# A change to a kernel

A Trainium2 kernel in Tile for eight cores. Each change is traced through the code before it is run; then its result is given, and at the end why.

## The inputs

From the reference program:

~~~python
D_MODEL = 2048
BATCH = 1
SEQ = 256
DEPTH = 2
CHUNK = 64
Q_BLOCK = 128
N_MIXERS = 2
N_ATTN_LAYERS = (DEPTH + 1) // 2
N_GDN_LAYERS = DEPTH // 2
RMS_EPS = 1e-6
DIFF_HEADS = D_MODEL // 256
DIFF_HEAD_DIM = 128
DIFF_QK_DIM = 2 * DIFF_HEADS * DIFF_HEAD_DIM
DIFF_V_DIM = DIFF_HEADS * 2 * DIFF_HEAD_DIM
LAMBDA_STD = 0.1
GDN_HEAD_DIM = 128
GDN_QK_HEADS = D_MODEL // 128
GDN_V_HEADS = 2 * GDN_QK_HEADS
GDN_REPEAT = GDN_V_HEADS // GDN_QK_HEADS
GDN_KEY_DIM = GDN_QK_HEADS * GDN_HEAD_DIM
GDN_VALUE_DIM = GDN_V_HEADS * GDN_HEAD_DIM
GDN_CONV = 4
GDN_IN_DIM = 2 * GDN_KEY_DIM + 2 * GDN_VALUE_DIM + 2 * GDN_V_HEADS
D_FF = ((8 * D_MODEL // 3 + 127) // 128) * 128
FFN_CONV = 3
kernel_name = 'hybrid_diffattn_gdn_convffn'
~~~

The reference program's inputs, by name, type and shape, before any split over the cores:

~~~text
x: bfloat16 [1, 256, 2048]
mixer_norm: bfloat16 [2, 2048]
ffn_norm: bfloat16 [2, 2048]
diff_w_qkv: bfloat16 [1, 2048, 6144]
diff_q_norm: bfloat16 [1, 128]
diff_k_norm: bfloat16 [1, 128]
diff_lambda_q1: bfloat16 [1, 128]
diff_lambda_k1: bfloat16 [1, 128]
diff_lambda_q2: bfloat16 [1, 128]
diff_lambda_k2: bfloat16 [1, 128]
diff_subln: bfloat16 [1, 256]
diff_w_o: bfloat16 [1, 2048, 2048]
gdn_w_in: bfloat16 [1, 2048, 12352]
gdn_conv_w: bfloat16 [1, 4, 8192]
gdn_A_log: bfloat16 [1, 32]
gdn_dt_bias: bfloat16 [1, 32]
gdn_norm: bfloat16 [1, 128]
gdn_w_out: bfloat16 [1, 4096, 2048]
ffn_w_up: bfloat16 [2, 2048, 11008]
ffn_conv_w: bfloat16 [2, 3, 11008]
ffn_conv_b: bfloat16 [2, 11008]
ffn_w_down: bfloat16 [2, 5504, 2048]
~~~

## The kernel

This version passes the check below. Parts that the changes do not touch are left out, as marked.

~~~python
import numpy as np
import ml_dtypes
from concourse import mybir
import concourse.bass as bass
A = mybir.AluOpType
F = mybir.ActivationFunctionType
BF = mybir.dt.bfloat16
FH = mybir.dt.float16
FP = mybir.dt.float32
X_ = mybir.AxisListType.X
AXES = ("core_a", "core_b", "hbm")
def input_shard_spec():
    return {
        "diff_w_o": (None, None, AXES),
        "ffn_w_down": (None, None, AXES),
        "gdn_w_out": (None, None, AXES),
        "ffn_norm": (None, AXES),
    }
def _consts():
    j = np.arange(128)[:, None]
    i = np.arange(128)[None, :]
    us = (j < i).astype(np.float32)
# ... lines 23 to 36 left out
def kernel(tc, ins, outs):
    nc = tc.nc
    V, S, T, P = nc.vector, nc.scalar, nc.tensor, nc.gpsimd
    GRP = [list(range(8))]
# ... lines 41 to 50 left out
    def nosync(a, b):
        tc.add_manual_dep(a.ins, b.ins.name,
                          mybir.DependencyInfo(mybir.DependencyClass.NoSync, mybir.DependencyReason.DATA), reason="order")
    def table(name):
        p = S.preload_act_table_set(name)
        for u in tab["users"]:
            nosync(p, u)
        tab["pre"], tab["users"] = p, []
    def tact(*a, **k):
        i = S.activation(*a, **k)
        nosync(i, tab["pre"])
        tab["users"].append(i)
        return i
    def wdma(o, i):
        d = nc.sync.dma_start(out=o, in_=i)
        if gate[0] is not None:
            tc.add_manual_dep(d.ins, gate[0].ins.name,
                              mybir.DependencyInfo(mybir.DependencyClass.Sync, mybir.DependencyReason.DATA),
                              reason="gate")
    with tc.sbuf_pool(name="sb", bufs=1) as pool, tc.psum_pool(name="pp", bufs=1) as pp:
        def sb(name, shape, dt=BF):
            return pool.tile(shape, dt, name=name)
        def mmb(name, shape=(128, 512), dt=FP):
            return pp.tile(list(shape), dt, name=name, tag="mm", bufs=6)
        def smb(name, shape=(128, 512), dt=FP):
            return pp.tile(list(shape), dt, name=name, tag="sm", bufs=2)
# ... lines 77 to 79 left out
        WZ = sb("WZ", [128, 16, 512])
        UP = sb("UP", [128, 16, 1392])
        DN = sb("DN", [128, 6, 8, 256])
        BIG = sb("BIG", [128, 6, 8, 256])
        XT = sb("XT", [128, 2, 8, 256])
        wqkv = B1[:].rearrange("p (k c) -> p k c", k=16)
        xnat = B3[:, 0:4096].rearrange("p (t c) -> p t c", t=2)
        h0 = B3[:, 4096:8192].bitcast(FH).rearrange("p (k t) -> p k t", k=16)
        cb = sb("cb", [128, 7 * 128])
        cf = sb("cf", [128, 3 * 128], FP)
        bias = sb("bias", [128, 384])
        identb, us, ui, m32, m32t, o64t, o128t = [cb[:, i * 128:(i + 1) * 128] for i in range(7)]
        identf, utri, onesf = [cf[:, i * 128:(i + 1) * 128] for i in range(3)]
        identh = sb("identh", [128, 128], FH)
        onesb = sb("onesb", [128, 2])
# ... lines 95 to 104 left out
        V0 = sb("V0", [16, 128])
        V1 = sb("V1", [15, 128])
        V2 = B2[0:16, 5120:5824]
        V3 = B2[0:4, 4096:5120]
# ... lines 109 to 116 left out
        for n in (1, 0, 2):
            for kg in range(4):
                ks = slice(kg * 4, kg * 4 + 4)
                wdma(wqkv[:, ks, n * 256:(n + 1) * 256], dq[:, ks, bass.ds(pid * 256 + n * 2048, 256)])
        nc.scalar.dma_start(out=V1[0:2, :], in_=rows(ins["diff_subln"][0]))
        nc.scalar.dma_start(out=V1[2:3, :], in_=ins["diff_q_norm"][:, :])
        nc.scalar.dma_start(out=V1[3:4, :], in_=ins["diff_k_norm"][:, :])
        nc.scalar.dma_start(out=bias[:], in_=biasd[bass.ds(pida, 1), :, :].rearrange("a p c -> (a p) c"))
        for n, nm in enumerate(("q1", "k1", "q2", "k2")):
            nc.gpsimd.dma_start(out=V1[4 + n:5 + n, :], in_=ins["diff_lambda_" + nm][:, :])
        nc.gpsimd.dma_start(out=V1[8:12, :], in_=ins["ffn_norm"].rearrange("l (j p) -> (l j) p", p=128))
        nc.gpsimd.dma_start(out=V1[12:14, :], in_=rows(ins["mixer_norm"][1, bass.ds(pidp * 256, 256)]))
        nc.gpsimd.dma_start(out=V1[14:15, :], in_=ins["gdn_norm"][:, :])
        nc.gpsimd.dma_start(out=cf[:], in_=cfd[:, :])
        nc.gpsimd.dma_start(out=cb[:, 128:896], in_=cbd[:, 128:896])
# ... lines 132 to 139 left out
            wdma(V3[:, 512:1024], ins["gdn_conv_w"][0][:, bass.ds(pid * 512 + 4096, 512)])
        wo = B2[:, 0:4096].rearrange("p (k c) -> p k c", k=16)
        wo_d = ins["diff_w_o"][0].rearrange("(k p) c -> p k c", p=128)
        for kg in range(2):
            wdma(wo[:, kg * 8:kg * 8 + 8, :], wo_d[:, kg * 8:kg * 8 + 8, :])
        def load_up(l, parts=((0, 0), (0, 1), (0, 2), (0, 3), (0, 4), (1, 0), (1, 1), (1, 2), (1, 3), (1, 4))):
            d = ins["ffn_w_up"][l].rearrange("(r j p) c -> j p r c", p=128, j=2)
            u = UP[:].rearrange("p (r j) c -> j p r c", j=2)
            for j, rg in parts:
                if rg == 4:
                    wdma(u[j][:, :, 688:752], d[j][:, :, bass.ds(pid * 688 + 6128, 64)])
                    continue
                rs = slice(rg * 2, rg * 2 + 2)
                wdma(u[j][:, rs, 0:688], d[j][:, rs, bass.ds(pid * 688, 688)])
                wdma(u[j][:, rs, 752:1392], d[j][:, rs, bass.ds(pid * 688 + 5504, 640)])
        def load_dn(l, pieces=(0, 1, 5, 2, 3, 4)):
            d = ins["ffn_w_down"][l].rearrange("(r q) c -> r q c", q=688)
            for t in pieces:
                if t == 5:
                    wdma(DN[16:64, 5, :, :], d[:, 640:688, :].rearrange("r p c -> p r c"))
                    continue
                for rg in range(2):
                    rs = slice(rg * 4, rg * 4 + 4)
                    wdma(DN[:, t, rs, :], d[rs, t * 128:(t + 1) * 128, :].rearrange("r p c -> p r c"))
        load_up(0, ((0, 0), (0, 1), (0, 2), (0, 3), (0, 4), (1, 0)))
        V.tensor_copy(identh[:], identb)
        C0 = sb("C0", [128, 16], FP)
        C1 = sb("C1", [128, 15], FP)
        ps = smb("psV0", (128, 512), BF)
        T.transpose(ps[:, 0:16], V0[:], identb[0:16, 0:16])
        V.tensor_copy(C0[:], ps[:, 0:16])
        msx = sb("msx", [128, 2], FP)
        junkb = BIG[:, 5].rearrange("p r c -> p (r c)")
        junk = sb("junk", [128, 256])
        dnf = DN[:, 2:6].rearrange("p a r c -> p (a r c)")
        dno = [0]
        def dsb(shape, dt=BF):
            n = int(np.prod(shape)) * (2 if dt == FP else 1)
            v = dnf[:, dno[0]:dno[0] + n]
            dno[0] += n
            if dt != BF:
                v = v.bitcast(dt)
            return v
        for k in range(16):
            pt = mmb("pt%d" % k, (128, 256), BF)
            for t in range(2):
                T.transpose(pt[:, t * 128:(t + 1) * 128], xnat[:, t, k * 128:(k + 1) * 128], identb)
            if k % 2 == 0:
                V.tensor_scalar(h0[:, k, :], pt[:], C0[:, k:k + 1], None, op0=A.mult)
            else:
                last_ev = S.activation(h0[:, k, :], pt[:], F.Copy, scale=C0[:, k:k + 1])
        for t in range(2):
            nosync(S.activation(junkb, xnat[:, t, :], F.Square, accum_out=msx[:, t:t + 1]), last_ev)
        mx = sb("mx", [128, 2], FP)
        V.tensor_scalar(mx[:], msx[:], 1.0 / 2048, 1e-6, op0=A.mult, op1=A.add)
# ... lines 195 to 197 left out
        V.tensor_scalar(emx[:], mx[:], 1e-6, None, op0=A.mult)
        tact(lx[:], mx[:], F.Ln)
        tact(rsx[:], lx[:], F.Exp, scale=-0.5)
        ssq = sb("ssq", [128, 2, 4], FP)
        rq = sb("rq", [128, 2, 4], FP)
        vt = dsb([512]).rearrange("p (a b) -> p a b", a=2)
        qn = dsb([1024], FH).rearrange("p (a b c) -> p a b c", a=2, b=4)
        qT = dsb([1024], FH).rearrange("p (a b) -> p a b", a=4)
        qgain = sb("qgain", [128, 1], FP)
        pqkv = {}
        for n in (1, 0, 2):
            pq = mmb("pq%d" % n)
            pqkv[n] = pq
            for k in range(16):
                for t in range(2):
                    T.matmul(pq[:, t * 256:(t + 1) * 256], h0[:, k, t * 128:(t + 1) * 128],
                             wqkv[:, k, n * 256:(n + 1) * 256], start=(k == 0 and t == 0), stop=(k == 15),
                             skip_group_check=True)
            if n == 1:
                ps = smb("psV1", (128, 512), BF)
                T.transpose(ps[:, 0:15], V1[:], identb[0:15, 0:15])
                V.tensor_copy(C1[:], ps[:, 0:15])
                V.tensor_scalar(qgain[:], C1[:, 2:3], 128.0 ** -0.5, None, op0=A.mult)
                lamp = sb("lamp", [128, 2], FP)
                V.tensor_tensor(lamp[:, 0:1], C1[:, 4:5], C1[:, 5:6], op=A.mult)
                V.tensor_tensor(lamp[:, 1:2], C1[:, 6:7], C1[:, 7:8], op=A.mult)
            if n == 2:
                psl = smb("psl")
                T.matmul(psl[:, 0:2], onesf, lamp[:], start=True, stop=True)
                continue
            for t in range(2):
                for m in range(2):
                    S.activation(junk[:, 0:128], pq[:, t * 256 + m * 128:t * 256 + (m + 1) * 128], F.Square,
                                 accum_out=ssq[:, t, n * 2 + m:n * 2 + m + 1])
            rr = rq[:, :, n * 2:n * 2 + 2]
            for t in range(2):
                V.tensor_scalar(rq[:, t, n * 2:n * 2 + 2], ssq[:, t, n * 2:n * 2 + 2], 1.0 / 128, emx[:, t:t + 1],
                                op0=A.mult, op1=A.add)
            tact(rr, rr, F.Ln)
            tact(rr, rr, F.Exp, scale=-0.5)
            for t in range(2):
                for m in range(2):
                    c = n * 2 + m
                    V.tensor_scalar(qn[:, t, c, :], pq[:, t * 256 + m * 128:t * 256 + (m + 1) * 128],
                                    rq[:, t, c:c + 1], None, op0=A.mult)
        for c in (2, 3, 0, 1):
            pt = mmb("ptq%d" % c, (128, 256), FH)
            for t in range(2):
                T.transpose(pt[:, t * 128:(t + 1) * 128], qn[:, t, c, :], identh[:])
            g_ = qgain[:] if c < 2 else C1[:, 3:4]
            if c % 2 == 0:
                V.tensor_scalar(qT[:, c, :], pt[:], g_, None, op0=A.mult)
            else:
                S.activation(qT[:, c, :], pt[:], F.Copy, scale=g_)
        lame = sb("lame", [128, 2], FP)
        tact(lame[:], psl[:, 0:2], F.Exp)
        nlam = sb("nlam", [128, 1], FP)
        V.tensor_tensor(nlam[:], lame[:, 1:2], lame[:, 0:1], op=A.subtract)
# ... lines 256 to 259 left out
        for s in range(2):
            psc = mmb("psc%d" % s)
            T.matmul(psc[:, 0:384], identb, bias[:], start=True, stop=False, skip_group_check=True)
            T.matmul(psc[:, 0:128], qT[:, s, 0:128], qT[:, 2 + s, 0:128], start=False, stop=False, skip_group_check=True)
            T.matmul(psc[:, 128:384], qT[:, s, 128:256], qT[:, 2 + s, 0:256], start=False, stop=True, skip_group_check=True)
            for qb, sl in ((0, slice(0, 128)), (1, slice(128, 384))):
                ix = qb * 2 + s
# ... lines 267 to 274 left out
        for qb, sl in ((0, slice(0, 128)), (1, slice(128, 384))):
            S.activation(pexp[:, 1, sl], pexp[:, 1, sl], F.Copy, scale=rl[:, qb * 2 + 1:qb * 2 + 2])
            lastc = V.scalar_tensor_tensor(aa[:, sl], pexp[:, 0, sl], rl[:, qb * 2:qb * 2 + 1], pexp[:, 1, sl], op0=A.mult, op1=A.add)
        for t in range(2):
            nosync(V.tensor_scalar(vt[:, t, :], pqkv[2][:, t * 256:(t + 1) * 256], rsx[:, t:t + 1], None, op0=A.mult), lastc)
        pat = mmb("pat", (128, 384), BF)
        for n in range(3):
            T.transpose(pat[:, n * 128:(n + 1) * 128], aa[:, n * 128:(n + 1) * 128], identb)
        V.tensor_copy(aT, pat[:])
        po = mmb("po")
# ... lines 285 to 291 left out
        tact(sso[:], sso[:], F.Ln)
        tact(sso[:], sso[:], F.Exp, scale=-0.5)
        on = dsb([512]).rearrange("p (a b) -> p a b", a=2)
        for t in range(2):
            if t == 0:
                V.tensor_scalar(on[:, t, :], po[:, t * 256:(t + 1) * 256], sso[:, t:t + 1], None, op0=A.mult)
            else:
                S.activation(on[:, t, :], po[:, t * 256:(t + 1) * 256], F.Copy, scale=sso[:, t:t + 1])
        oT = sb("oT", [128, 2, 256])
        with tc.collective(replica_groups=GRP, shared_outs=[BIG[:, 0], BIG[:, 1]], sems=2) as cc:
            for j in range(2):
                pt = mmb("pto%d" % j, (128, 256), BF)
                for t in range(2):
                    T.transpose(pt[:, t * 128:(t + 1) * 128], on[:, t, j * 128:(j + 1) * 128], identb)
                V.tensor_scalar(oT[:, j, :], pt[:], C1[:, j:j + 1], 0.8, op0=A.mult, op1=A.mult)
                cc.remote_dma_broadcast_einops(BIG[:, j], oT[:, j, :], remote_sem=cc.sems[j], repeat="R p f -> S p R f")
            for j in range(2):
                cc.wait_inc(cc.sems[j], 16, acquire=[BIG[:, j]])
        V.memset(DN[0:16, 5, :, :], 0.0)
        C2 = sb("C2", [128, 7, 16], FP)
        C3 = sb("C3", [128, 8, 4], FP)
        pc = smb("pc", (128, 512), BF)
        for n in range(7):
            lo = n * 128 if n < 5 else (624 if n == 5 else 560)
            w = 64 if n == 5 else 128
            T.transpose(pc[0:w, n * 16:(n + 1) * 16], V2[:, lo:lo + w], identb[0:16, 0:16])
        V.tensor_copy(C2[:, 0:5, :], pc[:, 0:80].rearrange("p (a b) -> p a b", b=16))
        V.tensor_copy(C2[0:64, 5, :], pc[0:64, 80:96])
        V.tensor_copy(C2[:, 6, :], pc[:, 96:112])
        pc3 = smb("pc3", (128, 512), BF)
        for n in range(8):
            T.transpose(pc3[:, n * 4:(n + 1) * 4], V3[:, n * 128:(n + 1) * 128], identb[0:4, 0:4])
        V.tensor_copy(C3[:], pc3[:, 0:32].rearrange("p (a b) -> p a b", b=4))
        wqk = B3[:].rearrange("p (k c) -> p k c", k=16)
# ... lines 326 to 329 left out
        def load_small():
            with nc.allow_non_contiguous_dma("gates"):
                wdma(wba[:, :, 0:4], win[:, :, bass.ds(pid * 4 + 12288, 4)])
                wdma(wba[:, :, 4:8], win[:, :, bass.ds(pid * 4 + 12320, 4)])
                wdma(adt[:, 0, :], ins["gdn_A_log"][0:1, bass.ds(pid * 4, 4)].partition_broadcast(128))
                wdma(adt[:, 1, :], ins["gdn_dt_bias"][0:1, bass.ds(pid * 4, 4)].partition_broadcast(128))
        def load_qk():
            for kg in range(4):
                ks = slice(kg * 4, kg * 4 + 4)
                for n in range(2):
                    wdma(wqk[:, ks, n * 256:(n + 1) * 256], win[:, ks, bass.ds(pid * 256 + n * 2048, 256)])
        def load_v(kgs=(0, 1, 2, 3)):
            for kg in kgs:
                ks = slice(kg * 4, kg * 4 + 4)
                wdma(wv[:, ks, :], win[:, ks, bass.ds(pid * 512 + 4096, 512)])
        def load_z():
            for kg in range(4):
                ks = slice(kg * 4, kg * 4 + 4)
                wdma(WZ[:, ks, :], win[:, ks, bass.ds(pid * 512 + 8192, 512)])
        def load_wout():
            for kg in range(4):
                wdma(wout[:, kg * 8:kg * 8 + 8, :], wout_d[:, kg * 8:kg * 8 + 8, :])
        def hook_a(i):
            gate[0] = i
            load_up(0, ((1, 1), (1, 2), (1, 3), (1, 4)))
        def hook_up0(i):
            gate[0] = i
            load_dn(0)
            load_small()
        def hook_b(i):
            gate[0] = i
            load_qk()
            load_v((0, 1))
        xo = sb("xo", [128, 2, 256], FP)
        xg = sb("xg", [128, 2, 256])
        xog = sb("xog", [128, 2, 256], FP)
        sq = sb("sq", [128, 2, 256])
        st = sb("st", [128, 2], FP)
        stall = sb("stall", [128, 8, 2], FP)
        stsum = sb("stsum", [128, 2], FP)
        rT = sb("rT", [128, 2], FP)
        rB = sb("rB", [128, 256], FP)
        def mix_down(nm, ktiles, gcol, first, early_a=None, early_b=None, hook=None):
            pst = smb("pst" + nm)
            pms = [mmb("pd%s%d" % (nm, m), (128, 256)) for m in range(2)]
            seen = [0, 0]
            tot = [sum(1 for q in ktiles if q[0] == m) for m in range(2)]
            with tc.collective(replica_groups=GRP, shared_outs=[XT[:, 0], XT[:, 1], stall[:]], sems=3) as cc:
                if first:
                    for m in range(2):
                        for t in range(2):
                            T.matmul(pms[m][:, t * 128:(t + 1) * 128], xown[:, t, m * 128:(m + 1) * 128], identb,
                                     start=(t == 0), stop=False, skip_group_check=True)
                def flush(m):
                    pm = pms[m]
                    if first:
                        V.tensor_scalar(xg[:, m, :], pm[:], gcol[m], None, op0=A.mult)
                    else:
                        V.scalar_tensor_tensor(xg[:, m, :], pm[:], gcol[m], xog[:, m, :], op0=A.mult, op1=A.add)
                    cc.remote_dma_broadcast_einops(XT[:, m], xg[:, m, :], remote_sem=cc.sems[m], repeat="R p f -> S p R f")
                    if first:
                        S.activation(xo[:, m, :], pm[:], F.Copy)
                    else:
                        V.tensor_tensor(xo[:, m, :], pm[:], xo[:, m, :], op=A.add)
                    S.activation(sq[:, m, :], xo[:, m, :], F.Square)
                for (m, w, a, ts_) in ktiles:
                    i_ = T.matmul(pms[m][:, ts_], w[:, m * 128:(m + 1) * 128], a, start=(seen[m] == 0 and not first),
                             stop=(seen[m] == tot[m] - 1), skip_group_check=True)
                    if hook and m == 0 and seen[m] == 0:
                        hook(i_)
                    seen[m] += 1
                    if seen[m] == tot[m]:
                        flush(m)
                cc.wait_inc(cc.sems[0], 16, acquire=[XT[:, 0]])
                if early_a:
                    early_a()
                for m in range(2):
                    for t in range(2):
                        T.matmul(pst[:, t:t + 1], sq[:, m, t * 128:(t + 1) * 128], onesb[:, 0:1],
                                 start=(m == 0 and t == 0), stop=(m == 1 and t == 1), skip_group_check=True)
                V.tensor_copy(st[:], pst[:, 0:2])
                cc.remote_dma_broadcast_einops(stall[:], st[:], remote_sem=cc.sems[2], repeat="R p f -> S p R f")
                if early_b:
                    early_b()
                cc.wait_inc(cc.sems[1], 16, acquire=[XT[:, 1]])
                cc.wait_inc(cc.sems[2], 16, acquire=[stall[:]])
        def next_xog(gcol):
            for m in range(2):
                S.activation(xog[:, m, :], xo[:, m, :], F.Copy, scale=gcol[m])
        def rstd_bcast(nm, hook=None):
            i_ = V.tensor_reduce(stsum[:], stall[:].rearrange("p r t -> p t r"), X_, A.add)
            if hook:
                hook(i_)
            V.tensor_scalar(stsum[:], stsum[:], 1.0 / 2048, 1e-6, op0=A.mult, op1=A.add)
            P.tensor_tensor(rT[:], stsum[:], nhalf[:, 0:2], op=A.pow)
            pr = smb("pr" + nm)
            for t in range(2):
                T.matmul(pr[:, t * 128:(t + 1) * 128], rT[:, t:t + 1].broadcast_to([128, 128]), identf,
                         start=(t == 0), stop=(t == 1), skip_group_check=True)
            S.activation(rB[:], pr[:, 0:256], F.Copy)
        ub = sb("ub", [128, 2, 2, 258], FH)
        tb = sb("tb", [128, 2, 2, 256], FH)
        tc1 = sb("tc1", [128, 2, 2, 256], FH)
        tc0 = sb("tc0", [128, 2, 2, 256], FH)
        V.memset(ub[:, :, :, 0:2], 0.0)
        act = sb("act", [128, 6, 256])
        sil = sb("sil", [128, 2, 256])
        class Up:
            def __init__(self, l, nm):
                self.l, self.nm = l, nm
                self.banks = None
            def run(self, t, j):
                if self.banks is None:
                    self.banks = {}
                if t not in self.banks:
                    self.banks[t] = mmb("up%s%d" % (self.nm, t))
                bank = self.banks[t]
                for r in range(8):
                    k = r * 2 + j
                    for s in range(2 if t < 5 else 1):
                        lh = UP[:, k, s * 752 + t * 128: s * 752 + (t + 1) * 128] if t < 5 else UP[:, k, 624:752]
                        i_ = T.matmul(bank[:, s * 256:(s + 1) * 256], lh, XT[:, j, r, :],
                                      start=(j == 0 and r == 0 and s == 0), stop=(j == 1 and r == 7),
                                      skip_group_check=True)
            def early_a(self):
                self.run(5, 0)
                self.run(0, 0)
            def early_b(self):
                for t in range(1, 4):
                    self.run(t, 0)
            def finish(self, hook=None):
                l = self.l
                order = [0, 1, 5, 2, 3, 4]
                with tc.collective(replica_groups=GRP,
                                   shared_outs=[BIG[:, t] if t < 5 else BIG[0:64, t] for t in range(6)], sems=6) as cc:
                    for n, t in enumerate(order):
                        if n == 4:
                            self.run(4, 0)
                        self.run(t, 1)
                        if n == 0:
                            rstd_bcast(self.nm, hook)
                        self.evac(t, n % 2, cc)
                    for t in order:
                        cc.wait_inc(cc.sems[t], 16, acquire=[BIG[:, t] if t < 5 else BIG[0:64, t]])
            def evac(self, t, z, cc):
                l, bank = self.l, self.banks[t]
                u, a2, a1, a0 = ub[:, z], tb[:, z], tc1[:, z], tc0[:, z]
                if t < 5:
                    V.tensor_tensor(u[:, :, 2:258], bank[:].rearrange("p (s c) -> p s c", s=2),
                                    rB[:].unsqueeze(1).broadcast_to([128, 2, 256]), op=A.mult)
                    for s in (1, 0):
                        col = lambda i: C2[:, t, s * 8 + i:s * 8 + i + 1]
                        S.activation(a2[:, s], u[:, s, 2:258], F.Identity, scale=col(l * 3 + 2), bias=col(6 + l))
                        S.activation(a1[:, s], u[:, s, 1:257], F.Copy, scale=col(l * 3 + 1))
                        V.tensor_scalar(a0[:, s], u[:, s, 0:256], col(l * 3), None, op0=A.mult)
                    V.tensor_tensor(a2, a2, a0, op=A.add)
                    V.tensor_tensor(a2, a2, a1, op=A.add)
                    tact(sil[:, z, :], a2[:, 1], F.Silu)
                    V.tensor_tensor(act[:, t, :], sil[:, z, :], a2[:, 0], op=A.mult)
                    cc.remote_dma_broadcast_einops(BIG[:, t], act[:, t, :], remote_sem=cc.sems[t], repeat="R p f -> S p R f")
                else:
                    V.tensor_tensor(u[:, 0, 2:258], bank[:, 0:256], rB[:], op=A.mult)
                    for s in (1, 0):
                        p_ = slice(s * 64, s * 64 + 64)
                        col = lambda i: C2[p_, 5 + s, s * 8 + i:s * 8 + i + 1]
                        S.activation(a2[p_, 0], u[p_, 0, 2:258], F.Identity, scale=col(l * 3 + 2), bias=col(6 + l))
                        V.tensor_scalar(a1[p_, 0], u[p_, 0, 1:257], col(l * 3 + 1), None, op0=A.mult)
                        V.tensor_scalar(a0[p_, 0], u[p_, 0, 0:256], col(l * 3), None, op0=A.mult)
                    V.tensor_tensor(a2[:, 0], a2[:, 0], a0[:, 0], op=A.add)
                    V.tensor_tensor(a2[:, 0], a2[:, 0], a1[:, 0], op=A.add)
                    tact(sil[0:64, z, :], a2[64:128, 0], F.Silu)
                    V.tensor_tensor(act[0:64, t, :], sil[0:64, z, :], a2[0:64, 0], op=A.mult)
                    cc.remote_dma_broadcast_einops(BIG[0:64, t], act[0:64, t, :], remote_sem=cc.sems[t], repeat="R p f -> S p R f")
        def dn_tiles():
            r_ = []
            for t in (0, 1, 5, 2, 3, 4):
                for r in range(8):
                    sl = slice(0, 128) if t < 5 else slice(0, 64)
                    r_.append((DN[sl, t, r, :], BIG[sl, t, r, :]))
            return r_
        ALL = slice(0, 256)
        def dn_seq():
            ts_ = dn_tiles()
            return [(m, w, a, ALL) for m in range(2) for (w, a) in ts_]
        g1 = [C1[:, 12:13], C1[:, 13:14]]
        g2 = [C1[:, 10:11], C1[:, 11:12]]
        up0 = Up(0, "f0")
        table("silu_and_others")
        mix_down("a", [(m, wo[:, r * 2 + j, :], BIG[:, j, r, :], ALL) for m in range(2) for j in range(2) for r in range(8)],
                 [C1[:, 8:9], C1[:, 9:10]], True, up0.early_a, up0.early_b, hook_a)
        up0.finish(hook_up0)
        next_xog(g1)
        korder = [r * 2 + j for j in range(2) for r in range(8)]
        xk = lambda k: XT[:, k % 2, k // 2, :]
        pair = {}
        def pairmm(nm, w, c0, js):
            if nm not in pair:
                pair[nm] = mmb("pp" + nm)
            pm = pair[nm]
            for j in js:
                for r in range(8):
                    for s_ in range(2):
                        i_ = T.matmul(pm[:, s_ * 256:(s_ + 1) * 256], w[:, r * 2 + j, c0 + s_ * 128:c0 + (s_ + 1) * 128],
                                      XT[:, j, r, :], start=(j == 0 and r == 0 and s_ == 0), stop=(j == 1 and r == 7),
                                      skip_group_check=True)
            return i_
        mix_down("b", dn_seq(), g1, False,
                 lambda: pairmm("k", wqk, 256, [0]), lambda: pairmm("q", wqk, 0, [0]), hook_b)
        pg = smb("pg")
        for n, k in enumerate(korder):
            for t in range(2):
                T.matmul(pg[:, t * 8:(t + 1) * 8], xk(k)[:, t * 128:(t + 1) * 128], wba[:, k, :],
                         start=(n == 0 and t == 0), stop=(n == 15), skip_group_check=True)
        pairmm("k", wqk, 256, [1])
        def hook_g(i):
            gate[0] = i
            load_v((2, 3))
            load_z()
            load_wout()
            load_up(1)
            load_dn(1)
        rstd_bcast("g", hook_g)
        pairmm("q", wqk, 0, [1])
        table("natural_log_exp_and_others")
        bgf = BIG[:].rearrange("p a r c -> p (a r c)")
        De = bgf[:, 0:3072].bitcast(FP).rearrange("p (a b) -> p a b", a=4)
        mats = [bgf[:, 3072 + i * 1024: 4096 + i * 1024].rearrange("p (m c) -> p m c", m=8) for i in range(8)]
        b3o = [0]
        def gsb(*shape):
            n = int(np.prod(shape))
            v = B3[:, b3o[0]:b3o[0] + n]
            b3o[0] += n
            if len(shape) == 2:
                return v.rearrange("p (a b) -> p a b", a=shape[0])
            return v.rearrange("p (a b c) -> p a b c", a=shape[0], b=shape[1])
        gu = sb("gu", [128, 2, 260], FH)
        V.memset(gu[:, :, 0:3], 0.0)
# ... lines 567 to 572 left out
        KK = gsb(2, 384)
        QK = gsb(2, 384)
        KD = gsb(4, 128)
        QD = gsb(4, 384)
# ... lines 577 to 579 left out
        N_, NT = mats[0], mats[1]
        def conv_pre(pm, n):
            V.tensor_tensor(gu[:, :, 3:259], pm[:].rearrange("p (s c) -> p s c", s=2),
                            rB[:].unsqueeze(1).broadcast_to([128, 2, 256]), op=A.mult)
            a3, a2, a1, a0 = tb[:, 0], tc1[:, 0], tb[:, 1], tc1[:, 1]
            for s_ in range(2):
                S.activation(a3[:, s_], gu[:, s_, 3:259], F.Copy, scale=C3[:, n + s_, 3:4])
                V.tensor_scalar(a1[:, s_], gu[:, s_, 1:257], C3[:, n + s_, 1:2], None, op0=A.mult)
                S.activation(a2[:, s_], gu[:, s_, 2:258], F.Copy, scale=C3[:, n + s_, 2:3])
                V.tensor_scalar(a0[:, s_], gu[:, s_, 0:256], C3[:, n + s_, 0:1], None, op0=A.mult)
            V.tensor_tensor(a1, a1, a0, op=A.add)
            V.tensor_tensor(a3, a3, a2, op=A.add)
            V.tensor_tensor(tc0[:, (n // 2) % 2], a3, a1, op=A.add)
            return tc0[:, (n // 2) % 2]
        gy = sb("gy", [128, 2, 8], FP)
# ... lines 595 to 601 left out
        tact(ea[:], adt[:, 0, :], F.Exp)
        tact(ge[:], ge[:], F.Exp, scale=-1.0)
        V.tensor_scalar(gy[:, :, 4:8], gy[:, :, 4:8], 0.0, None, op0=A.max)
        V.tensor_scalar(ea[:], ea[:], -1.0, None, op0=A.mult)
# ... lines 606 to 612 left out
        pG = smb("pG")
        T.matmul(pG[:, 0:4], utri, gs[:, 0, :], start=True, stop=True, skip_group_check=True)
        T.matmul(pG[:, 4:8], utri, gs[:, 1, :], start=False, stop=False, skip_group_check=True)
        T.matmul(pG[:, 4:8], onesf, gs[:, 0, :], start=False, stop=True, skip_group_check=True)
        Gt = sb("Gt", [128, 2, 4], FP)
        V.tensor_copy(Gt[:], pG[:, 0:8].rearrange("p (a b) -> p a b", b=4))
        ck = conv_pre(pair["k"], 2)
        pairmm("v0", wv, 0, [0])
        for hp in range(2):
            pb = mmb("pGb%d" % hp)
            for hh in range(2):
# ... lines 624 to 626 left out
                o = hh * 256
                T.matmul(pb[:, o:o + 256], gb0, cf[:, 128:384], start=(hh == 0), stop=False, skip_group_check=True)
                T.matmul(pb[:, o + 128:o + 256], gb1, utri, start=False, stop=True, skip_group_check=True)
                V.tensor_scalar(De[:, h, 0:256], pb[:, o:o + 256], Gt[:, 0, h:h + 1], 0.0, op0=A.subtract, op1=A.min)
                V.tensor_scalar(De[:, h, 256:384], pb[:, o + 128:o + 256], Gt[:, 1, h:h + 1], 0.0, op0=A.subtract, op1=A.min)
# ... lines 632 to 635 left out
        def qk_fin(c, n):
            tact(qk[:, n:n + 2, :], c, F.Silu)
            V.tensor_tensor(gsq[:], qk[:, n:n + 2, :], qk[:, n:n + 2, :], op=A.mult)
        def qk_stat(n):
            for s_ in range(2):
                for t in range(2):
                    T.matmul(pls[:, t * 4 + n + s_:t * 4 + n + s_ + 1], gsq[:, s_, t * 128:(t + 1) * 128], onesb[:, 0:1],
                             start=(n == 2 and s_ == 0 and t == 0), stop=(n == 0 and s_ == 1 and t == 1), skip_group_check=True)
        qk_fin(ck, 2)
        pairmm("v0", wv, 0, [1])
# ... lines 646 to 678 left out
                def f_(w_=w_, k2=k2):
                    if w_ == 0 and k2 == 0:
                        pair["v1"] = mmb("ppv1")
                    j, pm = w_, pair["v1"]
                    for s_ in range(2):
                        T.matmul(pm[:, s_ * 256:(s_ + 1) * 256], wv[:, k2 * 2 + j, 256 + s_ * 128:256 + (s_ + 1) * 128],
                                 XT[:, j, k2, :], start=(j == 0 and k2 == 0 and s_ == 0), stop=(j == 1 and k2 == 7),
                                 skip_group_check=True)
                fillers.append(f_)
        def v_fin(p):
            c = conv_pre(pair["v%d" % p], 4 + 2 * p)
            tact(vv[:, 2 * p:2 * p + 2, :], c, F.Silu)
        def v_tr(p):
            pt = smb("ptv%d" % p, (128, 512), BF)
            for s_ in range(2):
                for t in range(2):
                    T.transpose(pt[:, (t * 2 + s_) * 128:(t * 2 + s_ + 1) * 128], vv[:, 2 * p + s_, t * 128:(t + 1) * 128], identb)
            for t in range(2):
                V.tensor_scalar(vs[:, t, 2 * p:2 * p + 2, :], pt[:, t * 256:(t + 1) * 256].rearrange("p (a b) -> p a b", a=2),
                                ri[:, t, p:p + 1], None, op0=A.mult)
# ... lines 699 to 701 left out
                def f_(t=t, n=n, k=k):
                    if n == 0:
                        zb.append(mmb("pz%d" % t))
                    T.matmul(zb[t][:], xk(k)[:, t * 128:(t + 1) * 128], WZ[:, k, :], start=(n == 0), stop=(n == 15))
                    if n == 15:
                        tact(zz[:, t, :], zb[t][:], F.Silu, scale=rT[:, t:t + 1])
                zfill.append(f_)
        def fill(n, q_):
            for _ in range(min(n, len(q_))):
                q_.pop(0)()
# ... lines 712 to 720 left out
        V.tensor_tensor(Xa[0], N_, bc(m32), op=A.mult)
        S.activation(NT, pnt[:].rearrange("p (m c) -> p m c", m=8), F.Copy)
        V.tensor_tensor(XTa[0], NT, bc(m32t), op=A.mult)
        V.tensor_tensor(Sa, Xa[0], bc(identb), op=A.add)
        cnt = [0]
        def mm8(lhs, rhs, evac, nf=0, q_=None):
            for g in range(2):
                cnt[0] += 1
                pm = mmb("nw%d" % cnt[0])
                for m in range(4):
                    T.matmul(pm[:, m * 128:(m + 1) * 128], lhs[:, g * 4 + m, :], rhs[:, g * 4 + m, :], start=True, stop=True)
                evac(g, pm[:].rearrange("p (m c) -> p m c", m=4))
        def cp(dst):
            return lambda g, p: S.activation(dst[:, g * 4:g * 4 + 4, :], p, F.Copy)
        def cpv(dst):
            return lambda g, p: V.tensor_copy(dst[:, g * 4:g * 4 + 4, :], p)
        def acc(dst, src, op=A.add):
            return lambda g, p: V.tensor_tensor(dst[:, g * 4:g * 4 + 4, :], src[:, g * 4:g * 4 + 4, :], p, op=op)
# ... lines 739 to 741 left out
        for rnd in range(4):
# ... lines 743 to 748 left out
            if rnd == 0:
# ... lines 750 to 752 left out
                for hq in range(2):
# ... lines 754 to 756 left out
                    V.tensor_tensor(QK[:, hq, 0:128], pk[:, 0:128], ui, op=A.mult)
                    S.activation(QK[:, hq, 128:256], pk[:, 128:256], F.Copy)
                    V.tensor_tensor(QK[:, hq, 256:384], pk[:, 256:384], ui, op=A.mult)
                V.tensor_tensor(ri[:], ls[:, :, 2:4], lr[:, :, 2:4], op=A.mult)
# ... lines 761 to 767 left out
        for m in range(8):
            T.transpose(pst_[:, m * 128:(m + 1) * 128], Sa[:, m, :], identb)
        S.activation(STa, pst_[:].rearrange("p (m c) -> p m c", m=8), F.Copy)
        v_fin(1)
        NO, E = Xa[0], XTa[0]
        NO2, E2 = NT, XTa[1]
        V.tensor_tensor(NO, NT, bc(o64t), op=A.mult)
        V.tensor_tensor(NO2, NT, bc(o128t), op=A.mult)
# ... lines 776 to 791 left out
        TT = D2
        fill(4, zfill)
        hs = lambda p, h: p[:, h * 128:(h + 1) * 128]
        def scale_u(b, pw):
            for h in range(4):
                if h % 2 == 0:
                    V.tensor_scalar(uu[:, b, h, :], hs(pw, h), cj[:, b, h:h + 1], None, op0=A.mult)
                else:
                    S.activation(uu[:, b, h, :], hs(pw, h), F.Copy, scale=cj[:, b, h:h + 1])
        pw = mmb("pw0")
        for h in range(4):
# ... lines 803 to 826 left out
        def out_norm(t):
            for h in range(4):
                S.activation(junk[:, 0:128], hs(po_[t], h), F.Square, accum_out=so[:, t, h:h + 1])
            V.tensor_tensor(of[:, t, :], q3[:, t, :], so[:, t, :], op=A.mult)
            V.tensor_scalar(of[:, t, :], of[:, t, :], 1e-6, None, op0=A.add)
            P.tensor_tensor(of[:, t, :], of[:, t, :], nhalf[:, 0:4], op=A.pow)
            V.tensor_tensor(of[:, t, :], of[:, t, :], q2[:, t, :], op=A.mult)
        BG = BIG[:].rearrange("p a r c -> p (a r c)")[:, 0:8192].rearrange("p (t r f) -> p t r f", t=2, r=8)
        with tc.collective(replica_groups=GRP, shared_outs=[BG[:, t] for t in range(2)], sems=2) as cc:
            def out_send(t):
                pt = smb("ptog%d" % t, (128, 512), BF)
                for h in range(4):
                    V.scalar_tensor_tensor(og[:, t, h, :], hs(po_[t], h), of[:, t, h:h + 1], hs(zz[:, t], h), op0=A.mult, op1=A.mult)
                for h in range(4):
                    T.transpose(hs(pt, h), og[:, t, h, :], identb)
                V.tensor_scalar(ogT[:, t, :], pt[:], C1[:, 14:15], None, op0=A.mult)
                cc.remote_dma_broadcast_einops(BG[:, t], ogT[:, t, :], remote_sem=cc.sems[t], repeat="R p f -> S p R f")
            out_norm(0)
            fill(99, zfill)
            for h in range(4):
                T.matmul(hs(po_[1], h), QD[:, h, 128:256], uu[:, 0, h, :], start=True, stop=False)
                T.matmul(hs(po_[1], h), QD[:, h, 256:384], uu[:, 1, h, :], start=False, stop=True)
            out_send(0)
            out_norm(1)
            out_send(1)
            for t in range(2):
                cc.wait_inc(cc.sems[t], 16, acquire=[BG[:, t]])
        up1 = Up(1, "f1")
        next_xog(g2)
        mix_down("c", [(m, wout[:, r * 4 + h, :], BG[:, t, r, h * 128:(h + 1) * 128], slice(t * 128, (t + 1) * 128))
                       for t in range(2) for m in range(2) for r in range(8) for h in range(4)],
                 g2, False, up1.early_a, up1.early_b)
        up1.finish()
        yo = sb("yo", [128, 2, 256])
        yall = XT[:].rearrange("p a r c -> p a (r c)").rearrange("p a (r c) -> p a r c", r=8)
        tiles = dn_tiles()
        with tc.collective(replica_groups=GRP, shared_outs=[XT[:, 0], XT[:, 1]], sems=2) as cc:
            for t in range(2):
                pm = mmb("py%d" % t, (128, 256))
                for m in range(2):
                    T.matmul(pm[:, m * 128:(m + 1) * 128], xo[:, m, t * 128:(t + 1) * 128], identf,
                             start=(m == 0), stop=False, skip_group_check=True)
                for i, (w, a) in enumerate(tiles):
                    T.matmul(pm[:], a[:, t * 128:(t + 1) * 128], w, start=False, stop=(i == len(tiles) - 1),
                             skip_group_check=True)
                V.tensor_copy(yo[:, t, :], pm[:])
                cc.remote_dma_broadcast_einops(XT[:, t], yo[:, t, :], remote_sem=cc.sems[t], repeat="R p f -> S p R f")
            for t in range(2):
                cc.wait_inc(cc.sems[t], 16, acquire=[XT[:, t]])
        for t in range(2):
            nc.sync.dma_start(out=out[0, t * 128:(t + 1) * 128, :], in_=XT[:, t].rearrange("p r c -> p (r c)"))
~~~

## The check

Each version is built for the chip and then run in the instruction-level simulator with its race detector on. The run must end, and the outputs must be finite and agree with the reference within bounds. A version can fail by a data race, a semaphore race, a deadlock, NaN or inf, wrong values, a read of memory that it has not written, or a refusal by the build. The simulator fills memory that was never written with NaN and refuses most reads of bytes that still belong to an earlier tile. Tile gives a tile its slot at its first write; tiles of one tag take their slots in the order in which the code first writes them, while other ready work may be reordered; a deadlock over slots is found when the kernel is built.

## Change 1, to the kernel above

~~~diff
--- before.py
+++ after.py
@@ -152,7 +152,7 @@
                 rs = slice(rg * 2, rg * 2 + 2)
                 wdma(u[j][:, rs, 0:688], d[j][:, rs, bass.ds(pid * 688, 688)])
                 wdma(u[j][:, rs, 752:1392], d[j][:, rs, bass.ds(pid * 688 + 5504, 640)])
-        def load_dn(l, pieces=(0, 1, 5, 2, 3, 4)):
+        def load_dn(l, pieces=(0, 1, 2, 3, 4, 5)):
             d = ins["ffn_w_down"][l].rearrange("(r q) c -> r q c", q=688)
             for t in pieces:
                 if t == 5:
@@ -210,12 +210,12 @@
             pqkv[n] = pq
             for k in range(16):
                 for t in range(2):
-                    T.matmul(pq[:, t * 256:(t + 1) * 256], h0[:, k, t * 128:(t + 1) * 128],
-                             wqkv[:, k, n * 256:(n + 1) * 256], start=(k == 0 and t == 0), stop=(k == 15),
-                             skip_group_check=True)
+                    lastm = T.matmul(pq[:, t * 256:(t + 1) * 256], h0[:, k, t * 128:(t + 1) * 128],
+                                     wqkv[:, k, n * 256:(n + 1) * 256], start=(k == 0 and t == 0), stop=(k == 15),
+                                     skip_group_check=True)
             if n == 1:
                 ps = smb("psV1", (128, 512), BF)
-                T.transpose(ps[:, 0:15], V1[:], identb[0:15, 0:15])
+                nosync(T.transpose(ps[:, 0:15], V1[:], identb[0:15, 0:15]), lastm)
                 V.tensor_copy(C1[:], ps[:, 0:15])
                 V.tensor_scalar(qgain[:], C1[:, 2:3], 128.0 ** -0.5, None, op0=A.mult)
                 lamp = sb("lamp", [128, 2], FP)
@@ -223,7 +223,7 @@
                 V.tensor_tensor(lamp[:, 1:2], C1[:, 6:7], C1[:, 7:8], op=A.mult)
             if n == 2:
                 psl = smb("psl")
-                T.matmul(psl[:, 0:2], onesf, lamp[:], start=True, stop=True)
+                nosync(T.matmul(psl[:, 0:2], onesf, lamp[:], start=True, stop=True), lastm)
                 continue
             for t in range(2):
                 for m in range(2):
@@ -351,9 +351,10 @@
                 wdma(wout[:, kg * 8:kg * 8 + 8, :], wout_d[:, kg * 8:kg * 8 + 8, :])
         def hook_a(i):
             gate[0] = i
-            load_up(0, ((1, 1), (1, 2), (1, 3), (1, 4)))
+            load_up(0, ((1, 1), (1, 2)))
         def hook_up0(i):
             gate[0] = i
+            load_up(0, ((1, 3), (1, 4)))
             load_dn(0)
             load_small()
         def hook_b(i):
@@ -452,25 +453,22 @@
                                       start=(j == 0 and r == 0 and s == 0), stop=(j == 1 and r == 7),
                                       skip_group_check=True)
             def early_a(self):
-                self.run(5, 0)
                 self.run(0, 0)
             def early_b(self):
-                for t in range(1, 4):
+                for t in range(1, 6):
                     self.run(t, 0)
             def finish(self, hook=None):
-                l = self.l
-                order = [0, 1, 5, 2, 3, 4]
                 with tc.collective(replica_groups=GRP,
                                    shared_outs=[BIG[:, t] if t < 5 else BIG[0:64, t] for t in range(6)], sems=6) as cc:
-                    for n, t in enumerate(order):
-                        if n == 4:
-                            self.run(4, 0)
+                    for t in range(6):
                         self.run(t, 1)
-                        if n == 0:
+                        if t == 0:
                             rstd_bcast(self.nm, hook)
-                        self.evac(t, n % 2, cc)
-                    for t in order:
-                        cc.wait_inc(cc.sems[t], 16, acquire=[BIG[:, t] if t < 5 else BIG[0:64, t]])
+                        self.evac(t, t % 2, cc)
+                        if t >= 2:
+                            cc.wait_inc(cc.sems[t - 2], 16, acquire=[BIG[:, t - 2]])
+                    cc.wait_inc(cc.sems[4], 16, acquire=[BIG[:, 4]])
+                    cc.wait_inc(cc.sems[5], 16, acquire=[BIG[0:64, 5]])
             def evac(self, t, z, cc):
                 l, bank = self.l, self.banks[t]
                 u, a2, a1, a0 = ub[:, z], tb[:, z], tc1[:, z], tc0[:, z]
@@ -480,8 +478,12 @@
                     for s in (1, 0):
                         col = lambda i: C2[:, t, s * 8 + i:s * 8 + i + 1]
                         S.activation(a2[:, s], u[:, s, 2:258], F.Identity, scale=col(l * 3 + 2), bias=col(6 + l))
-                        S.activation(a1[:, s], u[:, s, 1:257], F.Copy, scale=col(l * 3 + 1))
-                        V.tensor_scalar(a0[:, s], u[:, s, 0:256], col(l * 3), None, op0=A.mult)
+                        if s == 1:
+                            S.activation(a1[:, s], u[:, s, 1:257], F.Copy, scale=col(l * 3 + 1))
+                            V.tensor_scalar(a0[:, s], u[:, s, 0:256], col(l * 3), None, op0=A.mult)
+                        else:
+                            V.tensor_scalar(a1[:, s], u[:, s, 1:257], col(l * 3 + 1), None, op0=A.mult)
+                            P.tensor_scalar(a0[:, s], u[:, s, 0:256], col(l * 3), None, op0=A.mult)
                     V.tensor_tensor(a2, a2, a0, op=A.add)
                     V.tensor_tensor(a2, a2, a1, op=A.add)
                     tact(sil[:, z, :], a2[:, 1], F.Silu)
@@ -502,7 +504,7 @@
                     cc.remote_dma_broadcast_einops(BIG[0:64, t], act[0:64, t, :], remote_sem=cc.sems[t], repeat="R p f -> S p R f")
         def dn_tiles():
             r_ = []
-            for t in (0, 1, 5, 2, 3, 4):
+            for t in range(6):
                 for r in range(8):
                     sl = slice(0, 128) if t < 5 else slice(0, 64)
                     r_.append((DN[sl, t, r, :], BIG[sl, t, r, :]))
@@ -511,6 +513,8 @@
         def dn_seq():
             ts_ = dn_tiles()
             return [(m, w, a, ALL) for m in range(2) for (w, a) in ts_]
+        man = tc.manual_schedule(engines={mybir.EngineType.PE})
+        man.__enter__()
         g1 = [C1[:, 12:13], C1[:, 13:14]]
         g2 = [C1[:, 10:11], C1[:, 11:12]]
         up0 = Up(0, "f0")
@@ -535,6 +539,7 @@
             return i_
         mix_down("b", dn_seq(), g1, False,
                  lambda: pairmm("k", wqk, 256, [0]), lambda: pairmm("q", wqk, 0, [0]), hook_b)
+        man.__exit__(None, None, None)
         pg = smb("pg")
         for n, k in enumerate(korder):
             for t in range(2):
@@ -851,6 +856,8 @@
             out_send(1)
             for t in range(2):
                 cc.wait_inc(cc.sems[t], 16, acquire=[BG[:, t]])
+        man = tc.manual_schedule(engines={mybir.EngineType.PE})
+        man.__enter__()
         up1 = Up(1, "f1")
         next_xog(g2)
         mix_down("c", [(m, wout[:, r * 4 + h, :], BG[:, t, r, h * 128:(h + 1) * 128], slice(t * 128, (t + 1) * 128))
@@ -875,3 +882,4 @@
                 cc.wait_inc(cc.sems[t], 16, acquire=[XT[:, t]])
         for t in range(2):
             nc.sync.dma_start(out=out[0, t * 128:(t + 1) * 128, :], in_=XT[:, t].rearrange("p r c -> p (r c)"))
+        man.__exit__(None, None, None)
~~~

### Trace

1. Hunks in the diff's order.
 - `load_dn`: default piece order becomes 0..5; it touches the order of the DN DMAs only.
 - The qkv loop: `lastm` names the last matmul; the `psV1` transpose and the `psl` matmul each get a NoSync edge to it. Tag "sm", PE only.
 - `hook_a` now loads UP parts (1,1), (1,2); `hook_up0` loads (1,3), (1,4) before `load_dn(0)`.
 - `early_a` and `early_b`: the j=0 passes now cover banks 0, then 1..5. Tag "mm", 6 slots.
 - `finish`: plain order 0..5, with the waits on `cc.sems[t - 2]` moved inside the loop.
 - `evac`: for s==0, a1 goes to Vector and a0 to GpSimd. Buffers `tc1`, `tc0`, `ub`, `C2`.
 - `dn_tiles`: order 0..5.
 - `manual_schedule` on PE, from before `g1` to after `mix_down("b")`, and from `up1` to the end.

2. `load_dn` order. Pieces 0..4 write `DN[:, t, rs, :]` and piece 5 writes `DN[16:64, 5]`. The same six pieces are written, and `V.memset(DN[0:16, 5, :, :], 0.0)` covers the remaining rows of the 64 read by `sl = slice(0, 64)`. `dn_tiles` pairs `DN[sl, t, r]` with `BIG[sl, t, r]` under one t, so the order is consistent. Closed.

3. `nosync(..., lastm)`. `nosync(a, b)` has the same argument order as `wdma`'s edge from the DMA to its gate, so a follows b. For n=1, `lastm` is the matmul with k=15, t=1 of `pq1`, and the transpose is traced after it. It needs `V1` and identb, and nothing feeding `lastm` comes from it. There is no cycle. For n=2 the same holds with `lamp`, computed in the n=1 trip. Closed.

4. The UP load split. Who writes each part of UP for layer 0, and when?
 - At the start: `load_up(0, ((0, 0), (0, 1), (0, 2), (0, 3), (0, 4), (1, 0)))`. All of j=0, and of j=1 only rg 0, that is r=0,1.
 - `hook_a`, called at the first m=0 ktile of `mix_down("a")`: (1,1) gives r=2,3 and (1,2) gives r=4,5.
 - `hook_up0`: (1,3) gives r=6,7 at columns 0:688 and 752:1392; (1,4) gives columns 688:752 for all r.
 With `u = UP[:].rearrange("p (r j) c -> j p r c", j=2)`, index (r, j=1) is k = 2r+1, so part (1,3) is k=13 and k=15.

5. When does `hook_up0` run? It is passed as `up0.finish(hook_up0)`, then to `rstd_bcast(self.nm, hook)`, which calls it after the `V.tensor_reduce`. In the changed `finish`, trip t=0:
 `self.run(t, 1)`
 `if t == 0: rstd_bcast(self.nm, hook)`
 So `run(0, 1)` is traced first, and the DMAs for k=13 and 15 are traced after it.

6. Run `run(0, 1)` by hand. `bank` is up bank 0. r=0: k=1, written at the start. r=2: k=5, from `hook_a`. r=5: k=11, from `hook_a`, part (1,2). r=6: k=13, s=0, `lh = UP[:, 13, 0:128]`; s=1, `UP[:, 13, 752:880]`. r=7: k=15, likewise. Does any earlier printed line write these? The only printed writes to UP are in `load_up`; the calls are the initial one, `hook_a`, `hook_up0`, and `load_up(1)` in `hook_g`, later still. The left-out lines, 77 to 79, 95 to 104 and 109 to 116 among them, are not seen; the former text of `hook_a` loaded (1,3) itself, which suggests that no other line does.

7. Could Tile put the DMA before the read? Dependencies follow the traced accesses: the read at k=13 comes first, so the later DMA to those bytes is a write after a read and must wait for the matmul. The manual PE order only fixes this further. UP has `bufs=1` and its first write was the initial load, so the slot belongs to UP, but these bytes were never filled. The matmul therefore reads unwritten memory, NaN in the simulator. With r=6 accumulating into bank 0, all of up bank 0 becomes NaN, then `act[:, 0]`, BIG, and the output. This occurs on every schedule and every core.

8. Are t=1..5 affected? For t=1, `run(1, 1)` is traced after the hook, so it waits for the DMAs. `run(5, 1)` reads columns 624:752, including part (1,4), also after the hook. For t=0 the columns 0:128 and 752:880 do not touch 688:752. Only t=0 is hit. Layer 1 is loaded whole by `load_up(1)` in `hook_g`, well before `up1`.

9. Banks. `mix_down("a")` takes 2 "mm" slots for `pms`; both are flushed before `early_a`. `run(0,0)` takes a third; `run(1..5, 0)` take five more, two of them needing the slots that `pms` release through `flush`'s reads by Vector and Scalar. Six live banks fit six slots. `pr` and `pst` use "sm", 2 slots. In `mix_down("b")`, `pms[0]` and `pms[1]` take slots of evacuated up banks. No circular need for a slot appears.

10. Waits. At t=2 the loop waits on `sems[0]` for 16, and the send of t=0 was traced at trip 0 on each core. At t=5 it waits on `sems[3]`; then 4 and 5 follow. Each send precedes its wait by two trips, so no core waits on a peer that waits on it. All six semaphores still get one wait each. Which engine runs `wait_inc` is not printed.

11. `P.tensor_scalar(a0[:, s], u[:, s, 0:256], col(l * 3), ...)`: fp16 SBUF input and output with an fp32 [128,1] scalar from `C2`. The Trainium skill bars GpSimd from PSUM, and no operand is in PSUM. Vector's `a2 + a0` reads it under a Tile dependency. Closed.

12. Forecast. The edges, the banks, the waits and the GpSimd operand all close on printed lines. The moved load does not: `run(0, 1)` reads `UP[:, 13]` and `UP[:, 15]` before any line has written them, on every schedule. The first fault met should be that read of never-written memory; the NaN in the bank and the output is its consequence.

Verdict before the run: it reads memory that it has not written, or goes out of bounds (chance of passing: 3 in 100).

### Result

The version read memory that it had not written, or went out of bounds.

~~~text
concourse.bass_interp.WorkerFailure: Worker process crashed during simulation: 1 (exit code 1), 3 (exit code 1), 4 (exit code 1), 5 (exit code 1), 6 (exit code 1), 7 (exit code 1), 8 (exit code 1)
Worker 1 raised RuntimeError: Attempt to read data for sbuf tensor UP_110 (id: 10) accessed memory that's uninitialized
(The other workers' errors are in this exception's `raised`, and on stderr.)
~~~

## Trying a fix

Steps 4 to 7 found this. Worker 1's message names `UP_110` as uninitialized: `run(0, 1)` reads k=13 and k=15 before `hook_up0` loads part (1, 3). That part must return to `hook_a`; (1, 4), first read by `run(4, 1)` or `run(5, 1)`, can stay.

~~~diff
--- before.py
+++ after.py
@@ -352,8 +352,8 @@
         def hook_a(i):
             gate[0] = i
-            load_up(0, ((1, 1), (1, 2)))
+            load_up(0, ((1, 1), (1, 2), (1, 3)))
         def hook_up0(i):
             gate[0] = i
-            load_up(0, ((1, 3), (1, 4)))
+            load_up(0, ((1, 4),))
             load_dn(0)
             load_small()
~~~

Bank 0 reads columns 0:128 and 752:880, which are then loaded for every k before `run(0, 1)`. Columns 688:752 of j=1 are read only by `run(5, 1)`, traced after the hook. No buffer is added. The remaining risk is a fault hidden behind the first one, in the manual PE order, the six live banks or the GpSimd operand; each closes on the printed lines. Chance of passing: 87 in 100.

The patched version passed the check.

The run confirms that part (1, 3) in `hook_a` cures the fault; it was not run on a chip. Given up is that part's move to `hook_up0`; (1, 4) stays there. The cause's "first read by `run(4, 1)` or `run(5, 1)`" is half false: `run(4, 1)` reads 512:640 and 1264:1392. "Must return to `hook_a`" is too strong: any place traced before `run(0, 1)` would do.

## Why change 1 failed

Tile follows accesses in the order in which they are traced, so a load traced after its reader becomes a write after that read and cannot precede it. Before the change `run` and `rstd_bcast` stood in the same order, protected by `hook_a` loading (1,1) to (1,4). On a chip, bank 0 would take whatever bytes lay in those two weight tiles, giving wrong values: harm by the code's order, not run.

The trace in hindsight. The forecast was right. Steps 4 to 7 decided it, and their indices recount correctly.

Step 10 is false in "At t=2 the loop waits on `sems[0]` for 16": `wait_inc` by default executes nothing and holds no engine. Later reads and writes of `BIG[:, t - 2]` on this core wait for the count. Its worry about cores waiting on each other in the loop therefore has no object, and no engine runs the call, as its last sentence supposes. Its "Each send precedes its wait by two trips" is also false for the last two: the send of t=4 is one trip before its wait, and that of t=5 is in the last trip, with its wait right after the loop.

Step 7's "every core" rests on the code, which all eight cores share; the message lists seven workers and omits 2. The NaN that step 7 foresees in the bank and output was not run, since the read was refused.

Step 6 leaned on unseen lines. The message names `UP_110` but no slice of it; with the passed patch, which restores only part (1, 3), it bears out that nothing there filled those bytes. No second fault showed. The patched version keeps the other hunks and passes, which settles under the check the doubts about slots, waits and the GpSimd operand.

To carry over. When a load is moved from one hook to a later one, find where the new hook is called and list the reads traced before that call, tile by tile. Tile will order a load traced after its reader behind that reader, not ahead of it.
